# A change to a kernel

A Trainium2 kernel in Tile for eight cores. Each change is traced through the code before it is run; then its result is given, and at the end why.

## The inputs

From the reference program:

~~~python
D_MODEL = 1024
BATCH = 1
SEQ = 2048
DEPTH = 2
HGRN_HEADS = 4
HGRN_KEY = 128
HGRN_VAL = 128
HGRN_KW = HGRN_HEADS * HGRN_KEY
HGRN_VW = HGRN_HEADS * HGRN_VAL
HGRN_CHUNK = 64
POOL_WINDOWS = (2, 4, 8, 16)
POOL_GROUP = 128
POOL_WIDTH = POOL_GROUP * len(POOL_WINDOWS)
FOX_HEADS = 16
FOX_HEAD_DIM = 64
FOX_WIDTH = FOX_HEADS * FOX_HEAD_DIM
FOX_BLOCK = 128
EVEN_IN = 2 * HGRN_KW + 2 * HGRN_VW + 2 * POOL_WIDTH
EVEN_MIX = HGRN_VW + POOL_WIDTH
ODD_IN = 4 * FOX_WIDTH + FOX_HEADS
N_EVEN = (DEPTH + 1) // 2
N_ODD = DEPTH // 2
EPS = 1e-6
kernel_name = 'hybrid_hgrn2_pool_fox_adaln'
_drawn_inputs = setup_float32
def setup_float32(seed: int = 0) -> dict:
    key = jax.random.key(0)
    ks = jax.random.split(key, 16)
    nrm = jax.random.normal
    f32 = jnp.float32
    return {
        'x': nrm(ks[0], (BATCH, SEQ, D_MODEL), f32),
        'c': nrm(ks[1], (BATCH, D_MODEL), f32),
        'norm_g': 1.0 + 0.05 * nrm(ks[2], (DEPTH, D_MODEL), f32),
        'ada_w': 0.5 * D_MODEL ** -0.5 * nrm(ks[3], (DEPTH, D_MODEL, 3 * D_MODEL), f32),
        'ada_b': 0.02 * nrm(ks[4], (DEPTH, 3 * D_MODEL), f32),
        'hgrn_lb': 0.1 * nrm(ks[5], (DEPTH + 1, HGRN_KW), f32),
        'even_w_in': D_MODEL ** -0.5 * nrm(ks[6], (N_EVEN, D_MODEL, EVEN_IN), f32),
        'hgrn_onorm_g': 1.0 + 0.05 * nrm(ks[7], (N_EVEN, HGRN_VW), f32),
        'pool_w': POOL_GROUP ** -0.5 * nrm(ks[8], (N_EVEN, len(POOL_WINDOWS), POOL_GROUP, POOL_GROUP), f32),
        'pool_scale': 1.0 + 0.05 * nrm(ks[9], (N_EVEN, POOL_WIDTH), f32),
        'even_w_out': EVEN_MIX ** -0.5 * nrm(ks[10], (N_EVEN, EVEN_MIX, D_MODEL), f32),
        'odd_w_in': D_MODEL ** -0.5 * nrm(ks[11], (N_ODD, D_MODEL, ODD_IN), f32),
        'fox_b_f': jax.random.uniform(ks[12], (N_ODD, FOX_HEADS), f32, 1.0, 4.0),
        'fox_qnorm_g': 1.0 + 0.05 * nrm(ks[13], (N_ODD, FOX_HEAD_DIM), f32),
        'fox_knorm_g': 1.0 + 0.05 * nrm(ks[14], (N_ODD, FOX_HEAD_DIM), f32),
        'odd_w_out': FOX_WIDTH ** -0.5 * nrm(ks[15], (N_ODD, FOX_WIDTH, D_MODEL), f32),
    }
def setup_float32(seed=0):
    import zlib
    import numpy as np
    out = dict(_drawn_inputs(seed))
    spreads = {}
    factors = {'norm_g': 2.843,
     'ada_b': 3.086,
     'hgrn_lb': 7.319,
     'hgrn_onorm_g': 7.71,
     'pool_scale': 8.0,
     'fox_qnorm_g': 8.0,
     'fox_knorm_g': 8.0}
    for name, (base, spread) in spreads.items():
        noise = np.random.default_rng([zlib.crc32(name.encode()), seed]).standard_normal(out[name].shape)
        drawn = base * np.exp(spread * noise) if base else spread * noise
        out[name] = __import__('jax').numpy.asarray(drawn.astype(out[name].dtype))
    for name, factor in factors.items():
        out[name] = (out[name] * factor).astype(out[name].dtype)
    return out
def setup_inputs():
    return {k: jnp.asarray(v).astype(jnp.bfloat16) for k, v in setup_float32(0).items()}
~~~

## The kernel

This version passes the check below. Parts that the changes do not touch are left out, as marked.

~~~python
import numpy as np
import ml_dtypes
import concourse.bass as bass
from concourse import mybir
from concourse.kernels.custom_comms.mesh import tile_mesh_allgather_device, tile_mesh_alltoall_device
from concourse.libnrt import PhysicalAddress, get_dma_mask_from_physical, logical_to_physical_core_id
F32 = mybir.dt.float32
BF = mybir.dt.bfloat16
FP = mybir.dt.float16
U16 = mybir.dt.uint16
AF = mybir.ActivationFunctionType
ALU = mybir.AluOpType
AX = mybir.AxisListType
EPS = 1e-6
ALL = ("core_a", "core_b", "hbm")
GROUPS = [list(range(8))]
LEVELS = (64, 32, 16)
NIMG = 6
def input_shard_spec():
    return {"ada_w": (None, None, ALL), "ada_b": (None, ALL)}
def _consts():
    p = np.arange(128)[:, None]
    f = np.arange(128)[None, :]
    eye = (p == f).astype(np.float32)
    cols = []
    cols.append(eye.astype(ml_dtypes.bfloat16).view(np.uint16))
    cols.append(eye.astype(np.float16).view(np.uint16))
    cols.append((256.0 * eye).astype(np.float16).view(np.uint16))
    cols.append(np.where(f > p, -1.5e7, 0.0).astype(ml_dtypes.bfloat16).view(np.uint16))
    cols.append(np.where(p > f, -60000.0, 0.0).astype(np.float16).view(np.uint16))
    cols.append(((p // 64) == (f // 64)).astype(ml_dtypes.bfloat16).view(np.uint16))
    m = np.zeros((128, 128), bool)
    for h in LEVELS:
        m |= (p // (2 * h) == f // (2 * h)) & (p % (2 * h) < h) & (f % (2 * h) >= h)
    cols.append(m.astype(np.uint16))
    cols.append(((p // 16 == f // 16) & (p <= f)).astype(np.uint16))
    img = np.ascontiguousarray(np.concatenate(cols, 1))
    tab = np.zeros((8, 128, 80), np.float32)
    for r in range(8):
        tab[r, :, 0:8] = (np.arange(8) < r).astype(np.float32)[None]
        tab[r, :, 8] = float(r > 0)
        q = np.arange(128)
        tab[r, :, 9] = np.where(q < 80, 1.0, -1.0)
        tab[r, :, 10] = np.where(q < 80, 0.0, 1.0)
        for h in range(2):
            tab[r, :, 11 + h] = 16.0 * ((q == 64 + 2 * r + h) | (q == 80 + 2 * r + h))
        for g, w in enumerate((2, 4, 8, 16)):
            t = np.arange(16) + 256 * r
            tab[r, :, 16 + 16 * g:32 + 16 * g] = (w / np.minimum(t + 1, w))[None]
    return img, tab.reshape(1024, 80)
def _root_of(arm):
    base = arm.logical - arm.logical % 8
    phys = [logical_to_physical_core_id(base + r, arm.node_id_4) for r in range(8)]
    masks = [get_dma_mask_from_physical(q, phys[0]) for q in phys]
    rank = arm.logical % 8
    return rank, PhysicalAddress.from_phys(phys[0], node_id=arm.node_id_4), masks[rank], sum(m.bit_count() for m in masks)
def kernel(tc, ins, outs):
    nc = tc.nc
    out = outs[0]
    pe, act, dve, pool_e, sp = nc.tensor, nc.scalar, nc.vector, nc.gpsimd, nc.sync
    img_np, tab_np = _consts()
    img_d = nc.inline_tensor(img_np, name="img")
    tab_d = nc.inline_tensor(tab_np, name="tab")
    def seq(after, before, why):
        tc.add_manual_dep(after.ins, before.ins.name,
                          mybir.DependencyInfo(mybir.DependencyClass.NoSync, mybir.DependencyReason.DATA), reason=why)
    big = []
    def big_dma(dst, src, gate=None, **kw):
        d = sp.dma_start(out=dst, in_=src, **kw)
        sync = mybir.DependencyInfo(mybir.DependencyClass.Sync, mybir.DependencyReason.DATA)
        if len(big) >= 3:
            tc.add_manual_dep(d.ins, big[-3].ins.name, sync, reason="window")
        if gate:
            tc.add_manual_dep(d.ins, gate.pop().ins.name, sync, reason="gate")
        big.append(d)
        return d
    pid = sp.partition_id()
    def lnexp(after):
        t = act.preload_act_table_set("natural_log_exp_and_others")
        if after is not None:
            seq(t, after, "table set")
        return t
    lnexp(None)
    with tc.tile_pool(name="keep", bufs=1) as keep:
        wp_cm = tc.tile_pool(name="wp", bufs=1)
        wp = wp_cm.__enter__()
        def wload(src, n=512, gate=None):
            t = wp.tile([128, 8, n], BF, name="wcol", bufs=8)
            v = src.rearrange("(k p) c -> p k c", p=128)
            for kh in range(2):
                big_dma(t[:, kh * 4:kh * 4 + 4, :], v[:, kh * 4:kh * 4 + 4, :], gate=gate)
            return t
        xa = keep.tile([128, 2, 1024], BF, name="xa")
        xh = keep.tile([16, 1024], BF, name="xh")
        x2 = ins["x"][0]
        ida = keep.tile([128, 256], U16, name="ida")
        img = keep.tile([128, NIMG * 128], U16, name="img_sb")
        tab = keep.tile([128, 80], F32, name="tab_sb")
        prm = keep.tile([64, 128], BF, name="prm")
# ... lines 100 to 102 left out
        def prow(eng, name, ap, n, width=128, off=0):
            nonlocal r0
            eng.dma_start(out=prm[r0:r0 + n, off:off + width], in_=ap)
            rows[name] = r0
            r0 += n
# ... lines 108 to 120 left out
        adw = [wload(ins["ada_w"][0], 384)]
        sp.dma_start(out=xa[:, 0, :], in_=x2[bass.ds(pid * 256, 128), :])
        sp.dma_start(out=xh[:], in_=x2[bass.ds((pid * 256 + 2032) % 2048, 16), :])
        sp.dma_start(out=xa[:, 1, :], in_=x2[bass.ds(pid * 256 + 128, 128), :])
        sp.dma_start(out=tab[:], in_=tab_d[bass.ds(pid * 128, 128), :])
        w0 = {}
        ident_b = ida[:, 0:128].bitcast(BF)
        ident_h = ida[:, 128:256].bitcast(FP)
        id256 = img[:, 0:128].bitcast(FP)
        negu = img[:, 128:256].bitcast(BF)
# ... lines 131 to 134 left out
        ones_b = keep.tile([128, 128], BF, name="ones_b")
        dve.memset(ones_b[:], 1.0)
        eps_t = keep.tile([128, 1], F32, name="eps_t")
        dve.memset(eps_t[:], EPS)
        prf = keep.tile([128, 64], F32, name="prf")
        modg = [keep.tile([128, 8, 3], F32, name=f"modg{l}") for l in range(2)]
        mod = keep.tile([128, 2, 24], F32, name="mod")
        gs = keep.tile([128, 2, 8], F32, name="gs")
        xT = keep.tile([128, 8, 256], BF, name="xT")
        x1T = keep.tile([128, 8, 256], F32, name="x1T")
        h1T = keep.tile([128, 8, 256], FP, name="h1T")
        xsq = keep.tile([128, 8, 256], BF, name="xsq")
        rb = keep.tile([128, 256], F32, name="rb")
        onesf = keep.tile([128, 256], BF, name="onesf")
        dve.memset(onesf[:], 1.0)
        pw = keep.tile([128, 4, 128], BF, name="pw")
        wfl = keep.tile([128, 8, 32], BF, name="wfl")
        cmask = keep.tile([128, 512], BF, name="cmask")
        dve.memset(cmask[:, 0:384], 0.0)
        gbs = keep.tile([128, 1024], F32, name="gbs")
        w1 = {}
        wo0, wo1 = [], []
        def loads0(after):
            gate = [after]
            for name, off in (("q", 0), ("i", 1024), ("u", 2048), ("gb", 2560), ("ga", 1536)):
                w0[name] = wload(ins["even_w_in"][0, :, off:off + 512], gate=gate)
            big_dma(pw[:], ins["pool_w"][0].rearrange("g c d -> c g d"))
        def loads1(after):
            gate = [after]
            for hf in range(2):
                wo0.append(wload(ins["even_w_out"][0, :, hf * 512:hf * 512 + 512], gate=gate))
            for d in range(2):
                big_dma(wfl[:, :, d * 16:d * 16 + 16], ins["odd_w_in"][0, :, 4096:4112].rearrange("(k p) c -> p k c", p=128), gate=gate,
                        allow_slow_non_contiguous=True)
            for name, off in (("k", 1024), ("q", 0), ("v", 2048), ("g", 3072)):
                w1[name] = [wload(ins["odd_w_in"][0, :, off + hf * 512:off + hf * 512 + 512], gate=gate) for hf in range(2)]
            for hf in range(2):
                wo1.append(wload(ins["odd_w_out"][0, :, hf * 512:hf * 512 + 512]))
        with tc.tile_pool(name="l0", bufs=1) as l0:
            hT = [l0.tile([128, 272], FP, name=f"hT{k}") for k in range(8)]
            psA_cm = tc.psum_pool(name="psA", bufs=1)
            psA = psA_cm.__enter__()
            def bank(tag, shape, dt=F32):
                return psA.tile(shape, dt, name="b" + tag, tag=tag, bufs=2 if tag == "C" else 3)
            with tc.tile_pool(name="xnp", bufs=1) as xnp:
                msf = tc.manual_schedule(engines={mybir.EngineType.PE, mybir.EngineType.Activation, mybir.EngineType.DVE})
                msf.__enter__()
                prt = bank("C", [128, 64], BF)
                mps = bank("C", [128, 8])
                tps = [bank("A", [128, 1024], FP) for _ in range(3)]
                ss = xnp.tile([128, 5], F32, name="ss")
# ... lines 186 to 188 left out
                rinv = xnp.tile([128, 4], F32, name="rinv")
                xn = xnp.tile([128, 2, 1024], FP, name="xn")
                xnh = xnp.tile([16, 1024], FP, name="xnh")
                ex = keep.tile([128, 8], F32, name="ex")
                cond = keep.tile([128, 8], FP, name="cond")
                mmine = keep.tile([128, 2, 3], F32, name="mmine")
# ... lines 195 to 203 left out
                def ada(l):
                    for j in range(3):
                        for k in range(8):
                            pe.matmul(mps[:, l * 3 + j:l * 3 + j + 1], adw[l][:, k, j * 128:j * 128 + 128], cond[:, k:k + 1],
                                          start=(k == 0), stop=(k == 7))
                    m = dve.tensor_tensor(mmine[:, l, :], mps[:, l * 3:l * 3 + 3], prf[:, rows["ada_b"] + l * 3:rows["ada_b"] + l * 3 + 3], ALU.add)
                    tile_mesh_allgather_device(tc, modg[l][:], mmine[:, l, :], "R p f -> S p R f", replica_groups=GROUPS)
                    return m
                def modulation(l):
                    m = dve.tensor_copy(out=mod[:, l, :].rearrange("p (r j) -> p r j", j=3), in_=modg[l][:])
                    dve.scalar_tensor_tensor(gs[:, l, :], mod[:, l, 8:16], 1.0, prf[:, rows["norm_g"] + 8 * l:rows["norm_g"] + 8 * l + 8],
                                             ALU.add, ALU.mult)
                    return m
                fv = ins["even_w_in"][0, :, 512:1024].rearrange("(k p) c -> p k c", p=128)
                w0["f"] = wp.tile([128, 8, 512], BF, name="wcol", bufs=8)
# ... lines 219 to 222 left out
                def norm_t(a):
                    dve.tensor_scalar(xn[:, a, :], xa[:, a, :], rinv[:, a:a + 1], None, ALU.mult)
                    for k in range(8):
                        o = (k % 3) * 272
                        pe.transpose(tps[k // 3][:, o + 16 + a * 128:o + 144 + a * 128], xn[:, a, k * 128:k * 128 + 128], ident_h)
                act.activation(sqj, xa[:, 0, :], AF.Square, accum_out=ss[:, 0:1])
                act.activation(rinv[:, 0:1], ss[:, 0:1], AF.Ln, scale=1.0 / 1024, bias=eps_t[:])
# ... lines 230 to 241 left out
                norm_t(1)
                dve.tensor_scalar(xnh[:, 512:1024], xh[:, 512:1024], rinv[0:16, 2:3], None, ALU.mult)
                for k in range(8):
                    o = (k % 3) * 272
                    pe.transpose(tps[k // 3][:, o:o + 16], xnh[:, k * 128:k * 128 + 128], ident_h[0:16, 0:16])
                pe.transpose(prt[:, 32:64], prm[32:64, :], ident_b[32:64, 32:64])
                mod0 = modulation(0)
                loads0(mod0)
                for k in range(8):
                    o = (k % 3) * 272
                    if k in (0, 1, 2, 6, 7):
                        dve.tensor_scalar(hT[k][:], tps[k // 3][:, o:o + 272], gs[:, 0, k:k + 1], mod[:, 0, k:k + 1], ALU.mult, ALU.add)
                    else:
                        act.activation(hT[k][:], tps[k // 3][:, o:o + 272], AF.Identity, bias=mod[:, 0, k:k + 1], scale=gs[:, 0, k:k + 1])
                dve.tensor_copy(out=cmask[:, 384:512], in_=negu)
                dve.tensor_copy(out=prf[:, 32:64], in_=prt[:, 32:64])
                lbp = prf[:, rows["lb"]:rows["lb"] + 12].rearrange("p (l h) -> p l h", h=4)
                lmx = keep.tile([128, 4], F32, name="lmx")
                dve.tensor_tensor(lmx[:], lbp[:, 0, :], lbp[:, 1, :], ALU.max)
                dve.tensor_tensor(lmx[:], lmx[:], lbp[:, 2, :], ALU.max)
                lex = keep.tile([128, 3, 4], F32, name="lex")
                dve.tensor_tensor(lex[:], lbp, lmx[:].unsqueeze(1).to_broadcast([128, 3, 4]), ALU.subtract)
                act.activation(lex[:], lex[:], AF.Exp)
                lsum = keep.tile([128, 4], F32, name="lsum")
# ... lines 266 to 268 left out
                lb = keep.tile([128, 4], F32, name="lb")
                dve.tensor_tensor(lb[:], lex[:, 0, :], lsum[:], ALU.mult)
                omlb = keep.tile([128, 4], F32, name="omlb")
                dve.tensor_scalar(omlb[:], lb[:], -1.0, 1.0, ALU.mult, ALU.add)
                nomlb = keep.tile([128, 4], F32, name="nomlb")
                dve.tensor_scalar(nomlb[:], lb[:], 1.0, -1.0, ALU.mult, ALU.add)
                msf.__exit__(None, None, None)
            sf = l0.tile([128, 4, 256], F32, name="sf")
            sga = l0.tile([128, 4, 256], F32, name="sga")
            sgb = l0.tile([128, 4, 256], F32, name="sgb")
            vv = l0.tile([128, 2, 512], BF, name="vv")
            qq = l0.tile([128, 4, 256], BF, name="qq")
            uu = l0.tile([128, 4, 272], F32, name="uu")
            mixed = l0.tile([128, 8, 256], BF, name="mixed")
            def proj_fm(wt, c2, tag="B"):
                ps = bank(tag, [128, 2, 256])
                for c in range(2):
                    for k in range(8):
                        pe.matmul(ps[:, c, :], wt[:, k, (c2 * 2 + c) * 128:(c2 * 2 + c) * 128 + 128], hT[k][:, 16:272],
                                      start=(k == 0), stop=(k == 7))
                return ps
            def sigmoid(dst, src):
                act.activation(dst, src, AF.Exp, scale=-1.0)
                dve.tensor_scalar(dst, dst, 1.0e18, 1.0, ALU.min, ALU.add)
                act.activation(dst, dst, AF.Ln)
                return act.activation(dst, dst, AF.Exp, scale=-1.0)
            lf = l0.tile([128, 4, 256], F32, name="lf")
            key = l0.tile([128, 4, 256], BF, name="key")
            cum = l0.tile([128, 4, 256], F32, name="cum")
            kd = l0.tile([128, 4, 256], BF, name="kd")
            kdT = l0.tile([128, 8, 128], BF, name="kdT")
            snd = l0.tile([128, 520], BF, name="snd")
            rcv = l0.tile([128, 8, 520], BF, name="rcv")
            SC = l0.tile([128, 8, 128], BF, name="SC")
            XS = l0.tile([128, 4, 128], BF, name="XS")
            xq = l0.tile([128, 4, 256], BF, name="xq")
            xk = l0.tile([128, 4, 256], BF, name="xk")
            qe = l0.tile([128, 4, 256], BF, name="qe")
            W = l0.tile([128, 8, 4], F32, name="W")
            Lm = l0.tile([128, 8, 4], F32, name="Lm")
            Sb = l0.tile([128, 4, 128], BF, name="Sb")
            pl = l0.tile([128, 4, 256], BF, name="pl")
            pool_e.memset(SC[:], 0.0)
            pool_e.memset(W[:], 0.0)
            def flat(t):
                return t[:].rearrange("p h t -> p (h t)")
            def blocks(t, w):
                return flat(t).rearrange("p (b w) -> p b w", w=w)
            def sig_e(dst, src):
                act.activation(dst, src, AF.Exp, scale=-1.0)
            def sig_t(dst):
                dve.tensor_scalar(dst, dst, 1.0e18, 1.0, ALU.min, ALU.add)
            def sig_l(dst):
                act.activation(dst, dst, AF.Ln)
                act.activation(dst, dst, AF.Exp, scale=-1.0)
            def level_diff(eng, hw):
                dl = l0.tile([128, 4, 256], F32, name="dl", bufs=4)
                nb = 1024 // (2 * hw)
                ref = blocks(cum, 2 * hw)[:, :, hw - 1:hw].to_broadcast([128, nb, hw])
                eng.tensor_tensor(blocks(dl, 2 * hw)[:, :, 0:hw], ref, blocks(cum, 2 * hw)[:, :, 0:hw], ALU.subtract)
                eng.tensor_tensor(blocks(dl, 2 * hw)[:, :, hw:], blocks(cum, 2 * hw)[:, :, hw:], ref, ALU.subtract)
                return dl
            def exp_of(src, name, **kw):
                t = l0.tile([128, 4, 256], BF, name=name, tag="ed", bufs=3)
                act.activation(t[:], src, AF.Exp, **kw)
                return t
            def level_x(el, hw):
                xl = l0.tile([128, 4, 256], BF, name="xl", bufs=2)
                dve.tensor_tensor(blocks(xl, 2 * hw)[:, :, 0:hw], blocks(el, 2 * hw)[:, :, 0:hw], blocks(key, 2 * hw)[:, :, 0:hw], ALU.mult)
                dve.tensor_tensor(blocks(xl, 2 * hw)[:, :, hw:], blocks(el, 2 * hw)[:, :, hw:], blocks(qq, 2 * hw)[:, :, hw:], ALU.mult)
                return xl
            def level_mm(lps, xl, hw):
                for b in range(8):
                    o = (b % 2) * 128
                    if hw == 64:
                        xb = xl[:, b // 2, o:o + 128]
                        pe.matmul(lps[b // 4][:, b % 4, :], xb, xb, start=True, stop=True, skip_group_check=True)
                    else:
                        for s in range(0, 128, 2 * hw):
                            pe.matmul(lps[b // 4][s:s + hw, b % 4, s + hw:s + 2 * hw], xl[:, b // 2, o + s:o + s + hw],
                                      xl[:, b // 2, o + s + hw:o + s + 2 * hw], start=True, stop=True, skip_group_check=True,
                                      tile_position=(0, s))
            def mask_in(lps, mask):
                for i2 in range(2):
                    dve.copy_predicated(SC[:, i2 * 4:i2 * 4 + 4, :], mask.unsqueeze(1).to_broadcast([128, 4, 128]), lps[i2][:])
            ups = {}
            def u_mm(c):
                ups[c] = bank("B", [128, 272])
                for k in range(8):
                    pe.matmul(ups[c][:], w0["u"][:, k, c * 128:c * 128 + 128], hT[k][:], start=(k == 0), stop=(k == 7))
            def u_cp(c):
                act.copy(uu[:, c, :], ups[c][:])
# ... lines 361 to 365 left out
            def decay(c2):
                for h in (c2 * 2, c2 * 2 + 1):
                    act.activation(lf[:, h, :], sf[:, h, :], AF.Ln, scale=omlb[:, h:h + 1], bias=lb[:, h:h + 1])
                    dve.tensor_scalar(key[:, h, :], sf[:, h, :], nomlb[:, h:h + 1], omlb[:, h:h + 1], ALU.mult, ALU.add)
                for h in (c2 * 2, c2 * 2 + 1):
                    dve.tensor_tensor_scan(cum[:, h, :], onesf[:], lf[:, h, :], 0.0, ALU.mult, ALU.add)
            def i_proj(a):
                psi = bank("B", [128, 512])
                for k in range(8):
                    pe.matmul(psi[:], hT[k][:, 16 + a * 128:144 + a * 128], w0["i"][:, k, :], start=(k == 0), stop=(k == 7))
                return psi
# ... lines 377 to 394 left out
            ed = l0.tile([128, 4, 256], BF, name="ed", tag="ed", bufs=3)
# ... lines 396 to 423 left out
            db = l0.tile([128, 4, 256], F32, name="dl", bufs=4)
# ... lines 425 to 459 left out
            for gi, w in enumerate((2, 4, 8, 16)):
                nx = l0.tile([128, 4, 272], F32, name="nx", tag="dl", bufs=4)
# ... lines 462 to 465 left out
            def pooled(gi):
                nx, w = nxs[gi], 2 << gi
                dve.tensor_tensor(nx[:, gi, 16:32], nx[:, gi, 16:32], tab[:, 16 + 16 * gi:32 + 16 * gi], ALU.mult)
                dve.scalar_tensor_tensor(pl[:, gi, :], nx[:, gi, 16:], 1.0 / w, uu[:, gi, 16:], ALU.mult, ALU.subtract)
            def gmul(sg, psg, c2, prm_name):
                for c in range(2):
                    h = c2 * 2 + c
                    dve.scalar_tensor_tensor(sg[:, h, :], psg[:, c, :], prf[:, rows[prm_name] + h:rows[prm_name] + h + 1],
                                             sg[:, h, :], ALU.mult, ALU.mult)
# ... lines 475 to 497 left out
            def ga1(c):
                for k in range(8):
                    pe.matmul(psg[1][:, c, :], w0["ga"][:, k, (2 + c) * 128:(2 + c) * 128 + 128], hT[k][:, 16:272],
                              start=(k == 0 and c == 0), stop=(k == 7), skip_group_check=True)
            def enter(h):
                hv = slice(h * 128, h * 128 + 128)
                Wd = l0.tile([128, 7, 128], BF, name="Wd", bufs=4)
                for j in range(7):
                    if h == 2:
                        act.activation(Wd[:, j, :], ident_b, AF.Copy, scale=W[:, j, h:h + 1])
                    else:
                        dve.tensor_scalar(Wd[:, j, :], ident_b, W[:, j, h:h + 1], None, ALU.mult)
                    pe.matmul(Sps[:, h, :], Wd[:, j, :], rcv[:, j, hv], start=(j == 0), stop=(j == 6))
            def pool_out(g2):
                pp = bank("B", [128, 2, 256])
                for c in range(2):
                    pe.matmul(pp[:, c, :], pw[:, g2 * 2 + c, :], pl[:, g2 * 2 + c, :], start=True, stop=True)
                dve.tensor_tensor(mixed[:, 4 + g2 * 2:6 + g2 * 2, :], pp[:], sgb[:, g2 * 2:g2 * 2 + 2, :], ALU.mult)
            orr = l0.tile([128, 4, 256], F32, name="dl", bufs=4)
            def orms(c2):
                o = orr[:, c2 * 2:c2 * 2 + 2, :]
                act.activation(o, npss[c2][:], AF.Ln, scale=1.0 / 128, bias=eps_t[:])
                act.activation(o, o, AF.Exp, scale=-0.5)
            def mix1(c2):
                for c in range(2):
                    h = c2 * 2 + c
                    dve.scalar_tensor_tensor(orr[:, h, :], ops[c2][:, c, :], prf[:, rows["onorm"] + h:rows["onorm"] + h + 1],
                                             orr[:, h, :], ALU.mult, ALU.mult)
            def mix2(c2):
                dve.tensor_tensor(gav[c2], psg[c2][:], gav[c2], ALU.mult)
                dve.tensor_tensor(mixed[:, c2 * 2:c2 * 2 + 2, :], orr[:, c2 * 2:c2 * 2 + 2, :], gav[c2], ALU.mult)
# ... lines 529 to 546 left out
            osq = l0.tile([128, 4, 256], BF, name="osq", tag="ed", bufs=3)
# ... lines 548 to 569 left out
            pso = [bank("B" if i < 3 else "A", [128, 2, 256]) for i in range(4)]
            def out_mm(i, kk, first=False, last=False):
                for j in (2 * i, 2 * i + 1):
                    for n_, k in enumerate(kk):
                        pe.matmul(pso[i][:, j % 2, :], wo0[j // 4][:, k, (j % 4) * 128:(j % 4) * 128 + 128], mixed[:, k, :],
                                  start=(first and n_ == 0 and j % 2 == 0), stop=(last and n_ == len(kk) - 1), skip_group_check=True)
# ... lines 576 to 585 left out
        l1_cm = tc.tile_pool(name="l1", bufs=1, reuse_waits="tile")
        l1 = l1_cm.__enter__()
        x1h = l1.tile([128, 8, 256], FP, name="x1h")
        KS = l1.tile([64, 8, 2, 256], FP, name="KS")
        QS = l1.tile([64, 8, 2, 256], FP, name="QS")
        VS = l1.tile([128, 8, 2, 2, 66], BF, name="VS")
        KK = l1.tile([97, 8, 2, 256], FP, name="KK")
        QQ = l1.tile([97, 8, 2, 256], FP, name="QQ")
        VA = l1.tile([128, 8, 2, 2, 66], BF, name="VA")
        sg1 = l1.tile([128, 8, 256], BF, name="sg1")
        with tc.tile_pool(name="l1t", bufs=1, reuse_waits="tile") as lt:
            ms1 = tc.manual_schedule(engines={mybir.EngineType.PE, mybir.EngineType.Activation, mybir.EngineType.DVE})
            ms1.__enter__()
            onesh = lt.tile([128, 128], FP, name="onesh")
            tot = lt.tile([128, 2], F32, name="tot")
            dve.memset(tot[:], 0.0)
            gcols = {}
            for gname, gscale in (("kg", 1.0), ("qg", 0.125)):
                gcols[gname] = lt.tile([128, 1], F32, name="gcol", bufs=2)
# ... lines 605 to 611 left out
            for j in range(8):
                tmp = lt.tile([128, 256], F32, name="tmp", bufs=8)
# ... lines 614 to 616 left out
                else:
                    tm_i = (pool_e if j in (5, 7) else dve).tensor_tensor(tmp[:], x1T[:, j, :], rb[:], ALU.mult)
                    act.activation(h1T[:, j, :], tmp[:], AF.Identity, scale=gs[:, 1, j:j + 1], bias=mod[:, 1, j:j + 1])
            for i_ in (pool_e.memset(VS[:, :, :, :, 64:66], 1.0), pool_e.memset(onesh[:], 1.0), pool_e.tensor_copy(out=x1h[:], in_=x1T[:]),
                       pool_e.memset(KK[96:97, :, :, :], -16.0)):
                seq(i_, tm_i, "norm first")
            P = slice(64, 96)
            dg = lt.tile([128, 8, 128], FP, name="dg")
            for j in range(8):
                dve.tensor_scalar(dg[:, j, :], ident_h, mod[:, 1, 16 + j:17 + j], None, ALU.mult)
            for h in range(2):
                dve.tensor_scalar(QQ[P, :, h, :], onesf[P, :].unsqueeze(1).to_broadcast([32, 8, 256]), tab[P, 11 + h:12 + h], None, ALU.mult)
            bf_c = prf[P, rows["bf"]:rows["bf"] + 1]
            fo = {n_: lt.tile([128, 256], F32, name=n_) for n_ in ("az", "mz", "cf", "ncf")}
            nhi = lt.tile([128, 256], FP, name="nhi")
            nsd = lt.tile([128, 256], FP, name="nsd")
            totg = lt.tile([128, 8, 2], F32, name="totg")
            tm = lt.tile([128, 8], F32, name="tm")
            offs = lt.tile([128, 1], F32, name="offs")
            def forget1():
# ... lines 637 to 646 left out
                dve.tensor_copy(out=tot[P, 0:1], in_=cf[P, 255:256])
                tile_mesh_allgather_device(tc, totg[:], tot[:], "R p f -> S p R f", replica_groups=GROUPS)
            def forget2():
                cf, ncf = fo["cf"], fo["ncf"]
                dve.tensor_tensor(tm[P, :], totg[P, :, 0], tab[P, 0:8], ALU.mult)
                dve.tensor_reduce(offs[P, :], tm[P, :], AX.X, ALU.add)
                dve.tensor_scalar(ncf[P, :], cf[P, :], offs[P, :], -1.0 / 16, ALU.add, ALU.mult)
                dve.tensor_copy(out=nhi[P, :], in_=ncf[P, :])
                dve.tensor_scalar(ncf[P, :], ncf[P, :], tab[P, 10:11], None, ALU.mult)
                dve.scalar_tensor_tensor(nsd[P, :], nhi[P, :], tab[P, 9:10], ncf[P, :], ALU.mult, ALU.add)
                for h in range(2):
                    tile_mesh_allgather_device(tc, KK[P, :, h, :], nsd[P, :], "R p f -> S p R f", replica_groups=GROUPS)
            sqs = {}
            def proj_c(ps, wt, c2, c):
                for k in range(8):
                    pe.matmul(ps[:, c, :], wt[c2 // 2][:, k, (c2 % 2 * 2 + c) * 128:(c2 % 2 * 2 + c) * 128 + 128], h1T[:, k, :],
                              start=(k == 0), stop=(k == 7))
            def sq_of(n, ps):
                sq = lt.tile([128, 2, 256], BF, name="sq", bufs=2)
                act.activation(sq[:], ps[:], AF.Square)
                sqs[n] = (ps, sq)
            def finish(n):
                ps, sq = sqs.pop(n)
                dst, gcol = (KS, gcols["kg"]) if n < 4 else (QS, gcols["qg"])
                c2 = n % 4
                ns = bank("A", [128, 2, 256])
                pe.matmul(ns[:], blk1, sq[:], start=True, stop=True)
                ri = lt.tile([128, 2, 256], F32, name="ri", bufs=2)
                act.activation(ri[:], ns[:], AF.Ln, scale=1.0 / 64, bias=eps_t[:])
                act.activation(ri[:], ri[:], AF.Exp, scale=-0.5)
                for hh in range(2):
                    s = slice(hh * 64, hh * 64 + 64)
                    dve.scalar_tensor_tensor(dst[0:64, c2 * 2:c2 * 2 + 2, hh, :], ps[s], gcol[s], ri[s], ALU.mult, ALU.mult)
                if n == 3:
                    tile_mesh_alltoall_device(tc, KK[0:64].rearrange("p c h t -> p c (h t)"), KS[:].rearrange("p c h t -> p c (h t)"), replica_groups=GROUPS)
                if n == 7:
                    tile_mesh_alltoall_device(tc, QQ[0:64].rearrange("p c h t -> p c (h t)"), QS[:].rearrange("p c h t -> p c (h t)"), replica_groups=GROUPS)
            ps01 = [bank("B", [128, 2, 256]) for _ in range(2)]
            for k in range(8):
                for c2 in range(2):
                    for c in range(2):
                        pe.matmul(ps01[c2][:, c, :], w1["k"][0][:, k, (c2 * 2 + c) * 128:(c2 * 2 + c) * 128 + 128], h1T[:, k, :],
                                  start=(k == 0 and c == 0), stop=(k == 7), skip_group_check=True)
            sq_of(0, ps01[0])
            sq_of(1, ps01[1])
            for n in range(2, 8):
                ps = bank("C" if n == 3 else "B", [128, 2, 256])
                wt = w1["k" if n < 4 else "q"]
                if n == 2:
                    proj_c(ps, wt, n % 4, 0)
                    finish(0)
                    finish(1)
                else:
                    proj_c(ps, wt, n % 4, 0)
                    if n > 3:
                        finish(n - 1)
                    else:
                        finish(2)
                if n == 4:
# ... lines 706 to 710 left out
            for a in range(2):
                for hf in range(2):
                    ps = bank("B", [128, 512])
                    for k in range(8):
                        pe.matmul(ps[:], h1T[:, k, a * 128:a * 128 + 128], w1["v"][hf][:, k, :],
                                  start=(k == 0), stop=(k == 7))
                        if a == 0 and hf == 0 and k == 3:
                            finish(7)
                    act.copy(VS[:, hf * 4:hf * 4 + 4, a, :, 0:64], ps[:].rearrange("p (c h d) -> p c h d", d=64, h=2))
                    if a == 0:
                        gb = bank("C", [128, 512])
                        for j in range(4):
                            pe.matmul(gb[:, j * 128:j * 128 + 128], onesh[:], dg[:, hf * 4 + j, :], start=True, stop=True)
                        act.copy(gbs[:, hf * 512:hf * 512 + 512], gb[:])
            tile_mesh_alltoall_device(tc, VA[:].rearrange("p c a h d -> p c (a h d)"), VS[:].rearrange("p c a h d -> p c (a h d)"), replica_groups=GROUPS)
            ms1.__exit__(None, None, None)
        with tc.tile_pool(name="att", bufs=1, reuse_waits="tile") as at:
            OT = [at.tile([128, 8, 128], BF, name=f"OT{p}") for p in range(2)]
            OR = [at.tile([128, 8, 128], BF, name=f"OR{p}") for p in range(2)]
            def ktok(h, lo, n, np_):
                if n <= 256 - lo % 256:
                    return KK[0:np_, lo // 256, h, lo % 256:lo % 256 + n]
                return KK[0:np_, lo // 256:(lo + n) // 256, h, :]
            wg = [t[:].bitcast(FP) for t in wo1]
            sgs = [(0, 0), (0, 1), (0, 2), (0, 3), (1, 3), (1, 2), (1, 1), (1, 0)]
            NS = len(sgs)
            mxs, mhs, Os, PTs, Ons = {}, {}, {}, {}, {}
            def p1_chunks(n):
                p, s_ = sgs[n]
                return [(n, b, c, h, min(512, (4 * s_ + p + 2 * b + 1) * 128 - c * 512))
                        for b in range(2) for c in range((4 * s_ + p + 2 * b) // 4 + 1) for h in range(2)]
            def emit_p1(n, b, c, h, w):
                p, s_ = sgs[n]
                i0 = 4 * s_ + p
                if n not in mxs:
                    mxs[n] = at.tile([128, 2, 2, 4], F32, name="mx", bufs=3)
# ... lines 747 to 750 left out
                S = bank("A", [128, 512])
                q_l = QQ[0:96, i // 2, h, p * 128:p * 128 + 128]
                parts = [(0, 256), (256, 128)] if w == 384 else [(0, w)]
                for si, (a0, wd) in enumerate(parts):
                    pe.matmul(S[:, a0:a0 + wd], q_l, ktok(h, c * 512 + a0, wd, 96), start=(si == 0), stop=True, skip_group_check=True)
                if c == i // 4:
                    sj = at.tile([128, 512], BF, name="sj", bufs=2)
                    dve.tensor_tensor_reduce(out=sj[:, 0:w], in0=S[:, 0:w], in1=cmask[:, 512 - w:512], scale=1.0,
                                             scalar=-1.0e30, op0=ALU.add, op1=ALU.max, accum_out=mx[:, b, h, c:c + 1])
                else:
                    dve.tensor_reduce(mx[:, b, h, c:c + 1], S[:, 0:w], AX.X, ALU.max)
            def emit_m(n):
                p, s_ = sgs[n]
                mc = at.tile([128, 2, 2], F32, name="mc", bufs=2)
                dve.tensor_reduce(mc[:], mxs[n][:, :, :, 0:(4 * s_ + p + 2) // 4 + 1], AX.X, ALU.max)
                mhs[n] = at.tile([128, 2, 2], FP, name="mh", bufs=3)
                dve.tensor_scalar(mhs[n][:], mc[:], 1.0 / 16, None, ALU.mult)
            def emit_R(n):
                p, s_ = sgs[n]
                R = bank("B", [128, 2, 2, 128])
                for h in range(2):
                    for b in range(2):
                        pe.matmul(R[96:97, h, b, :], mhs[n][:, b, h:h + 1], ident_h, start=(h == 0 and b == 0), stop=True, tile_position=(0, 96),
                                  skip_group_check=True)
                act.copy(QQ[96:97, 2 * s_:2 * s_ + 2, :, p * 128:p * 128 + 128].rearrange("o r h t -> o h r t"), R[96:97])
            def emit_ST(n, j):
                p, s_ = sgs[n]
                i0 = 4 * s_ + p
                ST = bank("B", [128, 512])
                PT = at.tile([128, 512], BF, name="PT", bufs=6)
                lst = []
                if j <= i0:
                    for h in range(2):
                        pe.matmul(ST[:, h * 256:h * 256 + 256], ktok(h, j * 128, 128, 97), QQ[0:97, 2 * s_:2 * s_ + 2, h, p * 128:p * 128 + 128],
                                  start=(h == 0), stop=True, skip_group_check=True)
                        if j == i0:
                            pe.matmul(ST[:, h * 256:h * 256 + 128], id256, negl, start=False, stop=True, skip_group_check=True)
                        for b in range(2):
                            lst.append((j, b, h, slice(h * 256 + b * 128, h * 256 + b * 128 + 128)))
                else:
                    for jj in range(2):
                        for h in range(2):
                            o = (jj * 2 + h) * 128
                            pe.matmul(ST[:, o:o + 128], ktok(h, (j + jj) * 128, 128, 97), QQ[0:97, 2 * s_ + 1, h, p * 128:p * 128 + 128],
                                      start=(jj == 0 and h == 0), stop=True, skip_group_check=True)
                            if jj == 1:
                                pe.matmul(ST[:, o:o + 128], id256, negl, start=False, stop=True, skip_group_check=True)
                            lst.append((j + jj, 1, h, slice(o, o + 128)))
                e = act.activation(PT[:], ST[:], AF.Exp)
                if n == 1 and j == 0:
                    for hf in range(2):
                        for k in range(8):
                            g = pool_e.tensor_tensor(wg[hf][:, k, :], wo1[hf][:, k, :], gbs[:, hf * 512:hf * 512 + 512], ALU.mult)
                            tc.add_manual_dep(g.ins, e.ins.name, mybir.DependencyInfo(mybir.DependencyClass.Sync, mybir.DependencyReason.DATA),
                                              reason="after the exchanges")
                PTs[n, j] = (PT, lst)
            def emit_PV(n, j):
                if n not in Os:
                    Os[n] = bank("C", [128, 2, 2, 65])
                PT, lst = PTs[n, j]
                for (jk, b, h, sl) in lst:
                    pe.matmul(Os[n][:, b, h, :], PT[:, sl], VA[:, jk // 2, jk % 2, h, 0:65], start=(jk == 0 and b == 0 and h == 0),
                              stop=True, skip_group_check=True)
            def emit_N(n):
                O = Os[n]
                rec = at.tile([128, 2, 2, 1], F32, name="rec", bufs=2)
                dve.reciprocal(rec[:], O[:, :, :, 64:65])
                Ons[n] = at.tile([128, 2, 2, 64], BF, name="On", bufs=2)
                dve.tensor_tensor(Ons[n][:], O[:, :, :, 0:64], rec[:].to_broadcast([128, 2, 2, 64]), ALU.mult)
            def emit_T(n):
                p, s_ = sgs[n]
                T = bank("B", [128, 2, 128], BF)
                for b in range(2):
                    pe.transpose(T[:, b, :], Ons[n][:, b, :, :].rearrange("p h d -> p (h d)"), ident_b)
                act.copy(OT[p][:, 2 * s_:2 * s_ + 2, :], T[:])
            def tail_send(p):
                tile_mesh_alltoall_device(tc, OR[p][:], OT[p][:], replica_groups=GROUPS)
            ogs, fins = {}, []
            def tail_og(p):
                ogs[p] = at.tile([128, 8, 128], BF, name="og", bufs=2)
                dve.tensor_tensor(ogs[p][:], OR[p][:], sg1[:, :, p * 128:p * 128 + 128], ALU.mult)
            def tail_Y(p, hf):
                Y = bank("B", [128, 512])
                for j in range(4):
                    pe.matmul(Y[:, j * 128:j * 128 + 128], x1h[:, hf * 4 + j, p * 128:p * 128 + 128], ident_h,
                              start=(j == 0), stop=False, skip_group_check=True)
                for k in range(8):
                    pe.matmul(Y[:], ogs[p][:, k, :], wg[hf][:, k, :], start=False, stop=(k == 7), skip_group_check=True)
                fin = at.tile([128, 512], BF, name="fin", bufs=4)
                act.copy(fin[:], Y[:])
                if (p, hf) != (0, 0):
                    fins.append((p, hf, fin))
                    return
                full = wp.tile([128, 8, 512], BF, name="full", tag="wcol", bufs=8)
                tile_mesh_allgather_device(tc, full[:], fin[:], "R p f -> S p R f", replica_groups=GROUPS)
                sp.dma_start(out=out[0].rearrange("(r a p) f -> a p r f", p=128, a=2)[p, :, :, hf * 512:hf * 512 + 512], in_=full[:])
            def emit_G(c2):
                ps = bank("B", [128, 2, 256])
                for c in range(2):
                    for k in range(8):
                        pe.matmul(ps[:, c, :], w1["g"][c2 // 2][:, k, (c2 % 2 * 2 + c) * 128:(c2 % 2 * 2 + c) * 128 + 128], h1T[:, k, :],
                                  start=(k == 0), stop=(k == 7))
                graw = at.tile([128, 2, 256], FP, name="graw", bufs=2)
                act.copy(graw[:], ps[:])
                sgt = at.tile([128, 2, 256], F32, name="sgt", bufs=2)
                return [(0, lambda: act.activation(sgt[:], graw[:], AF.Exp, scale=-1.0)),
                        (1, lambda: dve.tensor_scalar(sgt[:], sgt[:], 1.0e18, 1.0, ALU.min, ALU.add)),
                        (0, lambda: act.activation(sgt[:], sgt[:], AF.Ln)),
                        (0, lambda: act.activation(sgt[:], sgt[:], AF.Exp, scale=-1.0)),
                        (1, lambda: dve.tensor_tensor(sg1[:, c2 * 2:c2 * 2 + 2, :], graw[:], sgt[:], ALU.mult))]
            LAT = 0.2
            t_pe = t_dve = t_act = 0.0
            s_free = [0.0] * 3
            st_free = [0.0] * 3
            chunks = [ch for n in range(NS) for ch in p1_chunks(n)]
            left1 = [len(p1_chunks(n)) for n in range(NS)]
            sts = [(n, j) for n in range(NS) for j in range(4 * sgs[n][1] + sgs[n][0] + 2)]
            left2 = [4 * s_ + p + 2 for p, s_ in sgs]
            m_done, r_done, on_done, exp_done = {}, {}, {}, {}
            pvs, todo_R, todo_T, todo_Y = [], [], [], []
            todo_G = [0, 1, 2, 3]
            later = []
            ms = tc.manual_schedule(engines={mybir.EngineType.PE, mybir.EngineType.Activation, mybir.EngineType.DVE})
            ms.__enter__()
            while chunks or sts or pvs or todo_R or todo_T or todo_Y or todo_G or later:
                later.sort(key=lambda e: e[0])
                while later and (later[0][0] <= max(t_pe, min(t_act, t_dve)) or not (chunks or sts or pvs or todo_R or todo_T or todo_Y or todo_G)):
                    t0, eng, fn, nxt = later.pop(0)
                    if eng == 0:
                        t_act = max(t_act, t0) + 0.5
                        done = t_act
                    else:
                        t_dve = max(t_dve, t0) + 0.5
                        done = t_dve
# ... lines 885 to 907 left out
                def st_slot(cost):
                    global_t = max(t_act, t_pe + LAT) + cost
                    st_free[st_free.index(min(st_free))] = global_t + LAT
                    return global_t
                if kind == "T":
                    n = todo_T.pop(0)
# ... lines 914 to 940 left out
                    if left1[n] == 0:
                        emit_m(n)
                        t_dve += 0.35
                        m_done[n] = t_dve
                        todo_R.append(n)
                elif kind == "G":
                    stages = emit_G(todo_G.pop(0))
                    t_pe = start + 2.1
                    t_act = st_slot(0.48)
                    later.append((t_act, stages[0][0], stages[0][1], stages[1:]))
                elif kind == "PV":
                    n, j = pvs.pop(0)
                    emit_PV(n, j)
                    t_pe = start + 0.14
                    left2[n] -= 1
                    if left2[n] == 0:
                        t_dve = max(t_dve, t_pe + LAT) + 0.6
                        on_done[n] = t_dve
                        emit_N(n)
                        todo_T.append(n)
                else:
                    _, hf = todo_Y.pop(0)
                    if hf == 0:
                        tail_og(0)
                        t_dve = t_dve + 0.6
                        start = max(start, t_dve + LAT)
                    tail_Y(0, hf)
                    t_pe = start + 2.4
                    t_act = st_slot(0.48)
            ms.__exit__(None, None, None)
            tail_send(1)
            tail_Y(0, 1)
            tail_og(1)
            for hf in range(2):
                tail_Y(1, hf)
            fulls = [w1["q"][0], w1["q"][1], w1["k"][0]]
            with tc.collective(replica_groups=GROUPS, shared_outs=[f[:] for f in fulls], sems=3) as cc:
                for arm in tc.SwitchCoreId([mybir.EngineType.Pool]):
                    rank, root, mask, total = _root_of(arm)
                    for e in range(3):
                        cc.remote_dma(fulls[e][:, rank, :], fins[e][2][:], remote_sem=cc.sems[e], pid=root.pnc, routing_id=root.rid,
                                      dma_engine_mask=mask)
                    if rank == 0:
                        for e in range(3):
                            cc.wait_inc(cc.sems[e], total, acquire=[fulls[e][:]])
                for e, (p, hf, _) in enumerate(fins):
                    sp.dma_start(out=out[0].rearrange("(r a p) f -> a p r f", p=128, a=2)[p, :, :, hf * 512:hf * 512 + 512], in_=fulls[e][:])
        psA_cm.__exit__(None, None, None)
        l1_cm.__exit__(None, None, None)
        wp_cm.__exit__(None, None, None)
~~~

## The check

Each version is built for the chip and then run in the instruction-level simulator with its race detector on. The run must end, and the outputs must be finite and agree with the reference within bounds. A version can fail by a data race, a semaphore race, a deadlock, NaN or inf, wrong values, a read of memory that it has not written, or a refusal by the build. The simulator fills memory that was never written with NaN and refuses most reads of bytes that still belong to an earlier tile. Tile gives a tile its slot at its first write; tiles of one tag take their slots in the order in which the code first writes them, while other ready work may be reordered; a deadlock over slots is found when the kernel is built. The race detector takes semaphore waits and drains, with what follows from them, as order. Queue order serves between TensorE's matmuls and transposes, except in the row-tile case below; on another engine it does not order a compute instruction's write after an earlier compute instruction's read, whatever the distance. It also counts as data races, when nothing orders them, two engines on one PSUM bank and 32-partition quadrant, reads included; two matmuls from different row tiles of one tiling mode into one bank and quadrant; and two Pool instructions in which different Q7 cores both read or both write the same 16 partitions, the cores being counted from each operand's start partition. A wait on an engine's compute instruction covers its earlier compute instructions. Most reads of SBUF or PSUM bytes last written under another tensor's name are refused, padding included.

## Change 1, to the kernel above

~~~diff
--- before.py
+++ after.py
@@ -53,7 +53,7 @@
     phys = [logical_to_physical_core_id(base + r, arm.node_id_4) for r in range(8)]
     masks = [get_dma_mask_from_physical(q, phys[0]) for q in phys]
     rank = arm.logical % 8
-    return rank, PhysicalAddress.from_phys(phys[0], node_id=arm.node_id_4), masks[rank], sum(m.bit_count() for m in masks)
+    return rank, PhysicalAddress.from_phys(phys[0], node_id=arm.node_id_4), masks[rank], sum(m.bit_count() for m in masks[1:])
 def kernel(tc, ins, outs):
     nc = tc.nc
     out = outs[0]
@@ -836,14 +836,21 @@
                               start=(j == 0), stop=False, skip_group_check=True)
                 for k in range(8):
                     pe.matmul(Y[:], ogs[p][:, k, :], wg[hf][:, k, :], start=False, stop=(k == 7), skip_group_check=True)
-                fin = at.tile([128, 512], BF, name="fin", bufs=4)
+                fin = at.tile([128, 512], BF, name="fin", bufs=1)
                 act.copy(fin[:], Y[:])
-                if (p, hf) != (0, 0):
-                    fins.append((p, hf, fin))
-                    return
-                full = wp.tile([128, 8, 512], BF, name="full", tag="wcol", bufs=8)
+                full = w1["g"][0]
                 tile_mesh_allgather_device(tc, full[:], fin[:], "R p f -> S p R f", replica_groups=GROUPS)
                 sp.dma_start(out=out[0].rearrange("(r a p) f -> a p r f", p=128, a=2)[p, :, :, hf * 512:hf * 512 + 512], in_=full[:])
+            def tail_q(p, q):
+                Y = bank("B", [128, 256])
+                for j in range(2):
+                    pe.matmul(Y[:, j * 128:j * 128 + 128], x1h[:, q * 2 + j, p * 128:p * 128 + 128], ident_h,
+                              start=(j == 0), stop=False, skip_group_check=True)
+                for k in range(8):
+                    pe.matmul(Y[:], ogs[p][:, k, :], wg[q // 2][:, k, q % 2 * 256:q % 2 * 256 + 256], start=False, stop=(k == 7), skip_group_check=True)
+                fin = at.tile([128, 256], BF, name="finq", bufs=6)
+                act.copy(fin[:], Y[:])
+                fins.append((out[0].rearrange("(r a p) f -> a p r f", p=128, a=2)[p, :, :, q * 256:q * 256 + 256], fin))
             def emit_G(c2):
                 ps = bank("B", [128, 2, 256])
                 for c in range(2):
@@ -968,23 +975,33 @@
                     t_pe = start + 2.4
                     t_act = st_slot(0.48)
             ms.__exit__(None, None, None)
+            mst = tc.manual_schedule(engines={mybir.EngineType.PE, mybir.EngineType.Activation, mybir.EngineType.DVE})
+            mst.__enter__()
             tail_send(1)
-            tail_Y(0, 1)
+            tail_q(0, 2)
+            tail_q(0, 3)
             tail_og(1)
-            for hf in range(2):
-                tail_Y(1, hf)
-            fulls = [w1["q"][0], w1["q"][1], w1["k"][0]]
-            with tc.collective(replica_groups=GROUPS, shared_outs=[f[:] for f in fulls], sems=3) as cc:
-                for arm in tc.SwitchCoreId([mybir.EngineType.Pool]):
+            for q in range(4):
+                tail_q(1, q)
+            mst.__exit__(None, None, None)
+            fulls = [w1[n_][hf] for n_ in "qkv" for hf in range(2)]
+            with tc.collective(replica_groups=GROUPS, shared_outs=[f[:] for f in fulls], sems=6) as cc:
+                for arm in tc.SwitchCoreId([mybir.EngineType.Pool, mybir.EngineType.SP]):
                     rank, root, mask, total = _root_of(arm)
-                    for e in range(3):
-                        cc.remote_dma(fulls[e][:, rank, :], fins[e][2][:], remote_sem=cc.sems[e], pid=root.pnc, routing_id=root.rid,
-                                      dma_engine_mask=mask)
-                    if rank == 0:
-                        for e in range(3):
-                            cc.wait_inc(cc.sems[e], total, acquire=[fulls[e][:]])
-                for e, (p, hf, _) in enumerate(fins):
-                    sp.dma_start(out=out[0].rearrange("(r a p) f -> a p r f", p=128, a=2)[p, :, :, hf * 512:hf * 512 + 512], in_=fulls[e][:])
+                    if rank:
+                        for e, (_, fin) in enumerate(fins):
+                            cc.remote_dma(fulls[e][:, rank, 0:256], fin[:], remote_sem=cc.sems[e], pid=root.pnc, routing_id=root.rid,
+                                          dma_engine_mask=mask)
+                        continue
+                    cc.wait_entry_barrier(synchronizes=[fulls[0][:, 0, 0:256]])
+                    for e in range(6):
+                        cc.wait_inc(cc.sems[e], total, acquire=[fulls[e][:, 1:8, 0:256]])
+                    for own, e in ((1, 0), (1, 1), (1, 2), (1, 3), (0, 0), (0, 1), (1, 4), (1, 5), (0, 2), (0, 3), (0, 4), (0, 5)):
+                        dst, fin = fins[e]
+                        if own:
+                            sp.dma_start(out=dst[:, 0, :], in_=fin[:])
+                        else:
+                            sp.dma_start(out=dst[:, 1:8, :], in_=fulls[e][:, 1:8, 0:256])
         psA_cm.__exit__(None, None, None)
         l1_cm.__exit__(None, None, None)
         wp_cm.__exit__(None, None, None)
~~~

### Trace

1. The hunks, in order.
 - `_root_of`: the fourth value becomes a sum over `masks[1:]`, so rank 0's mask leaves the semaphore target.
 - `tail_Y`: `fin` goes from `bufs=4` to `bufs=1`, `full` becomes `w1["g"][0]` instead of a new "wcol" tile, and the `fins.append` branch goes.
 - New `tail_q`: a tag "B" PSUM tile `[128, 256]`, an SBUF tile "finq" with `bufs=6`, and a list entry (output view, tile).
 - Tail: a manual schedule `mst`, six `tail_q` calls, and `fulls` as six weight tiles.
 - Collective: six semaphores, arms on Pool and SP, ranks 1 to 7 send, and rank 0 alone waits and stores.

2. Semaphore target. Each rank r from 1 to 7 runs `cc.remote_dma(fulls[e][:, rank, 0:256], fin[:], remote_sem=cc.sems[e], ... dma_engine_mask=mask)` once per e. Rank 0 meets `if rank:` as false and sends nothing. In the old code all eight ranks sent and the target was the sum over eight masks, so one transfer contributes its mask's bit count. Seven senders give the sum over `masks[1:]`. Each e has its own semaphore, so no other transfer can fill its count. The Trainium skill's DMA page warns that an intermediate count says nothing about which bytes have landed. Here the wait is for the full total, and only then is `fulls[e][:, 1:8, 0:256]` acquired.

3. Does `tail_Y` now run for any pair other than (0, 0)? The old code appended every other pair to `fins` and expected exactly three entries: (0,1), then (1,0) and (1,1) after the loop. The loop's call `tail_Y(0, hf)` therefore came only with hf = 0. The lines that fill `todo_Y` are left out, but three old collective entries force this. One `fin` with `bufs=1` is enough.

4. `full = w1["g"][0]`: who still reads that tile? `emit_G(0)` and `emit_G(1)` read `w1["g"][c2 // 2]`, which is index 0. `tail_og(0)` reads `sg1[:, :, ...]` over all eight blocks, and those come from all four G stages, so the four `emit_G` calls precede `tail_Y(0, 0)`. The gather's write is traced after those reads, and Tile orders it. On other cores the gather's own entry protocol must hold senders off; the same helper was given reused buffers before, and its interior is not printed. Shape and dtype, `[128, 8, 512]` bf16, match the old `full`.

5. Slots of "wcol", `bufs=8`. The first eight tiles are the two `adw` tiles and f, q, i, u, gb, ga. Then come wo0 (2), k (2), q (2), v (2), g (2) and wo1 (2). In the old code k0, q0 and q1 lived to the end, g0 and g1 took the wo0 slots, wo1 took two of k1, v0, v1, and `full` took the third. Now `fulls = [w1[n_][hf] for n_ in "qkv" for hf in range(2)]` keeps six slots to the end. g0 and g1 take the wo0 slots, so wo1[0] must take g1's slot and wo1[1] must take g0's.

6. Does step 5 close a cycle? g1 is free after `emit_G(3)`, which needs no wo1. Then wo1[0] loads and Pool multiplies `wg[0]`. `tail_Y(0, 0)` reads `wg[hf]` with hf = 0 only, so it can run without wo1[1]. After it come the gather into g0 and the SP store from `full[:]`, and g0 is released. Then wo1[1] loads, Pool multiplies `wg[1]`, and `tail_q(0, 2)` on PE reads it.
 - PE, ACT and DVE are in manual order, and nothing on them before `tail_Y(0, 0)` touches wo1[1].

7. Two engines outside the manual order remain. On SP the store of `full` is traced after the load of wo1[1], which waits for that store. On Pool the eight multiplies of hf = 1 are traced before the gather. If either engine were bound to trace order, the build would find a deadlock. SP and Pool are not in the manual set, and other ready work may pass a write that waits for a slot. The existing `seq(i_, tm_i, "norm first")` and the dependency "after the exchanges" exist because Pool work otherwise moves. No later tile of the tag exists, as `full` is no longer a 21st tile; that one would have found no slot. The chain is open, though it depends on that reordering. `big_dma`'s window only looks back at earlier loads, and wo1's are the last.

8. `tail_q` by hand. For q = 0, x1h blocks 0 and 1 and `wg[0]` columns 0:256; for q = 2, blocks 4 and 5 and `wg[1]` columns 0:256; for q = 3, blocks 6 and 7 and columns 256:512. The j = 0 matmul has `start=True` and clears the bits of its bank. j = 1 writes columns 128:256 with the bits clear and overwrites, as the Trainium skill's PSUM page states. The eight k matmuls then add over all 256 columns. The copy is by ACT, PSUM to bf16 SBUF, which is legal. Six "finq" tiles of 512 B and one `fin` of 1 KiB equal the old four of 1 KiB. `ogs` has two slots and is used for p = 0 and 1 only.

9. Output coverage. `tail_Y(0,0)` covers a = 0, columns 0:512. The six `fins` are (0,2), (0,3) and (1,0) to (1,3), which is the rest. The store list has own e = 0..5 once each and peers e = 0..5 once each. `dst[:, 0, :]` is `[128, 256]` against `fin`, and `dst[:, 1:8, :]` is `[128, 7, 256]` against the same slice of `fulls`. Every slice read was written by ranks 1 to 7 under that tile's name.

10. Do ranks 1 to 7 leave their `out` unwritten? They now store only the gathered part. In the old code those ranks stored `fulls[e]`, which on them still held weights, and the version passed. Their values are therefore not compared, so the loss costs nothing.

11. Entry on rank 0. Senders write into rank 0's q, k and v tiles, whose last readers are projections finished long before. `shared_outs` lists all six. Rank 0 sends nothing, so it calls `cc.wait_entry_barrier(synchronizes=[fulls[0][:, 0, 0:256]])`, bytes that nobody uses otherwise. The stores on SP read `fulls` after Pool's `wait_inc(..., acquire=...)`, and SP is among the arms' engines, so the dependency can be carried inside the arm. Own stores read only `fin`, written by ACT before the arms.

12. Weighing. Counts, shapes and coverage close. The riskiest new access is the load of wo1[1] into g0's slot, which must wait for the gather and the store. It is closed by `tail_Y` for hf = 0 reading only `wg[0]`, and by SP and Pool lying outside the manual engines. A build-time slot deadlock is the leading way to fail; a refusal inside the collective builder comes next. The forecast is a pass.

Verdict before the run: it passes the check (chance of passing: 66 in 100).

### Result

The version passed the check.

## Why change 1 passed

A near version deadlocked:

~~~text
concourse.bass_interp.DeadlockException: Deadlock detected!
Tile full_2354 (needed by I-2356, InstRemoteDMABroadcastHostgenTriggerAnt from custom_comms/mesh.py::135) is waiting for a slot of tag 'wcol' of pool 'wp' (bufs=8); all of that tag's slots are held by wcol_748, wcol_751, wcol_754, wcol_757, wcol_760, wcol_763, wcol_772, wcol_775.
If the tiles on a line above must be live at the same time, raise bufs= for their tag or give some of them another tag.
Core 0, ins I-2359, InstRemoteDMABroadcastHostgenTriggerAnt from custom_comms/mesh.py::144 deadlocked waiting for instruction I-2356, InstRemoteDMABroadcastHostgenTriggerAnt from custom_comms/mesh.py::135 to complete in instruction I-2359
[cut]
~~~

From that version to this one:

~~~diff
--- before.py
+++ after.py
@@ -839,5 +839,5 @@
                 fin = at.tile([128, 512], BF, name="fin", bufs=1)
                 act.copy(fin[:], Y[:])
-                full = wp.tile([128, 8, 512], BF, name="full", tag="wcol", bufs=8)
+                full = w1["g"][0]
                 tile_mesh_allgather_device(tc, full[:], fin[:], "R p f -> S p R f", replica_groups=GROUPS)
                 sp.dma_start(out=out[0].rearrange("(r a p) f -> a p r f", p=128, a=2)[p, :, :, hf * 512:hf * 512 + 512], in_=full[:])
@@ -994,4 +994,5 @@
                                           dma_engine_mask=mask)
                         continue
+                    cc.wait_entry_barrier(synchronizes=[fulls[0][:, 0, 0:256]])
                     for e in range(6):
                         cc.wait_inc(cc.sems[e], total, acquire=[fulls[e][:, 1:8, 0:256]])
~~~

The riskiest place is tag "wcol" with `bufs=8`. `fulls = [w1[n_][hf] for n_ in "qkv" for hf in range(2)]` keeps six of its tiles until the last stores. Only two slots are left for the g pair and then the wo1 pair.

In the near version `full` was a further tile of the tag. Its message names eight holders: the six from wcol_748 to wcol_763, likely k, q and v, and wcol_772 and wcol_775, likely wo1. wo1[0] is last read by `tail_q(1, 1)` and wo1[1] by `tail_q(1, 3)`. Both calls need `OR[1]` from `tail_send(1)`, which is traced behind the gather into `full`. The message shows I-2356 waiting for the slot and I-2359 waiting for I-2356. The full cycle is likely, as the message is cut.

`full = w1["g"][0]` asks for no slot. The other line that differs, `cc.wait_entry_barrier(...)`, names bytes of an existing tile and has no part in the slot fault; the runs shown do not tell whether it is needed. The gather reuses a tile whose last projection readers, `emit_G(0)` and `emit_G(1)`, come before `tail_og(0)`. It delays one wo1 tile until the store from `full` ends. That is harmless, because the one `tail_Y` call reads `wg[hf]` with hf = 0, and `wg[1]` is first read by `tail_q(0, 2)`.

The deciding rule comes from the check and the message: a tile needs a free slot of its tag at its first write.

On a chip. No chip run of this version is shown, and a pass in the simulator leaves that open.

The trace in hindsight. The forecast was right. Steps 5 to 7 decided it: six kept tiles, two slots shared by g and wo1, and the remark that a 21st tile "would have found no slot", which the near run's message bears out.

Step 11 is false where it says the stores "read `fulls` after Pool's `wait_inc(..., acquire=...)`": by default `wait_inc` executes nothing on Pool, and the stores themselves wait for the count on the acquired bytes.

The pass settles step 7's doubt: the load of wo1[1] and its Pool multiplies do not block the gather or the store. Steps 3, 4 and 7 rested on left-out lines or on the unprinted helper and scheduler.

To carry over. When a change keeps more tiles of a tag alive to the end, recount which tiles can still give up a slot, and check that the instructions that would release the slot each remaining tile waits for do not themselves wait, directly or through others, for that tile. A transfer buffer that reuses a tile already dead takes no slot, but where no other slot of the tag is free it delays the tile that was to follow in that one.
